# A change to a kernel

A Trainium2 kernel in raw Bass. Each change is traced through the code before it is run; then its result is given, and at the end why.

## The inputs

From the reference program:

~~~python
D_MODEL = 1024
BATCH = 1
SEQ = 2048
DEPTH = 1
D_MIX = D_MODEL
D_ATTN = D_MIX // 2
D_POOL = D_MIX - D_ATTN
HEAD_DIM = 64
N_Q_HEADS = D_ATTN // HEAD_DIM
N_KV_HEADS = 2
Q_PER_KV = N_Q_HEADS // N_KV_HEADS
D_KV = N_KV_HEADS * HEAD_DIM
WINDOW = 128
BLOCK = 128
N_BUCKETS = 32
MAX_DISTANCE = 128
POOL_WINDOWS = (2, 4, 8, 16)
N_POOL_GROUPS = len(POOL_WINDOWS)
POOL_GROUP = D_POOL // N_POOL_GROUPS
D_IN = 2 * D_ATTN + 2 * D_KV + 2 * D_POOL
EPS = 1e-6
NEG = -1e30
D_A = D_MODEL
D_B = D_MODEL
D_MIX_2 = D_A + D_B
N_GROUPS_A = 8
N_HEADS_B = 8
HEAD_DIM_B = D_B // N_HEADS_B
CHUNK = 128
SHORT_CONV = 3
FILTER_EMB = 33
FILTER_HIDDEN = 64
DECAY_TARGET = 1e-2
FAST_DECAY_PCT = 0.3
SLOW_DECAY_PCT = 1.5
D_IN_2 = 4 * D_A + 3 * D_B
_drawn_inputs = setup_inputs
def setup_inputs(seed=0):
    out = dict(first_inputs(seed))
    for name, value in second_inputs(seed + 1).items():
        if name != "x":
            out[name + "_2"] = value
    return out
def setup_inputs(seed=0):
    import zlib
    import numpy as np
    out = dict(_drawn_inputs(seed))
    spreads = {}
    factors = {'attn_sink': 8.0,
     'conv_b_2': 200.0,
     'filt_w1_2': 179.26,
     'filt_b1_2': 200.0,
     'filt_freq1_2': 200.0,
     'filt_w2_2': 168.854,
     'filt_b2_2': 200.0,
     'filt_freq2_2': 200.0,
     'filt_w3_2': 164.152,
     'filt_b3_2': 200.0,
     'filt_freq3_2': 200.0,
     'filt_w_out_2': 157.571,
     'sgu_norm_w_2': 11.095,
     'sgu_norm_b_2': 27.904,
     'sgu_b_2': 5.165,
     'conv_w_2': 2.972,
     'hyena_skip_2': 3.103}
    for name, (base, spread) in spreads.items():
        noise = np.random.default_rng([zlib.crc32(name.encode()), seed]).standard_normal(out[name].shape)
        drawn = base * np.exp(spread * noise) if base else spread * noise
        out[name] = __import__('jax').numpy.asarray(drawn.astype(out[name].dtype))
    for name, factor in factors.items():
        out[name] = (out[name] * factor).astype(out[name].dtype)
    return out
~~~

## The kernel

This version passes the check below. Parts that the changes do not touch are left out, as marked.

~~~python
import math
from contextlib import ExitStack
import concourse.bass as bass
import numpy as np
from concourse import mybir
F32 = mybir.dt.float32
F32R = mybir.dt.float32r
ALU = mybir.AluOpType
ACT = mybir.ActivationFunctionType
AX_X = mybir.AxisListType.X
P = 128
D = 1024
S = 2048
# ... lines 14 to 24 left out
PAD = 16
# ... lines 26 to 34 left out
HID = 64
def filter_row(eng, dst, src, rows, r, loaded):
    k, n = (0, 0) if r == 0 else ((r + 2) // 3, (r + 2) % 3)
    for half in range(2):
        row = bass.AP(src.tensor, (n * rows + k) * S + 1024 * half, [[0, HID], [1, 1024]])
        eng.dma_start(dst[HID * half:HID * half + HID], row).then_inc(loaded, 16)
# ... lines 41 to 53 left out
def filter_op(v, link, W, q, acc, bufs, rows, row_in, row_used):
# ... lines 55 to 67 left out
    elif m == 0:
        used(stt(total, row(3 * k - 2), w, acc, ALU.mult, ALU.add), 3 * k - 2)
    elif m == 1:
        link(v.tensor_tensor(back, total, acc, ALU.subtract))
    elif m == 2:
        link(v.tensor_tensor(miss, total, back, ALU.subtract))
    elif m == 3:
        link(v.tensor_tensor(miss, acc, miss, ALU.subtract))
    elif m == 4:
        link(stt(back, row(3 * k - 1), wh, back, ALU.mult, ALU.subtract))
    elif m == 5:
        link(stt(back, row(3 * k), wh, back, ALU.mult, ALU.add))
    elif m == 6:
        used(stt(back, row(3 * k - 1), wl, back, ALU.mult, ALU.add), 3 * k - 1)
    elif m == 7:
        used(stt(back, row(3 * k), wl, back, ALU.mult, ALU.add), 3 * k)
    elif m == 8:
        link(v.tensor_tensor(miss, miss, back, ALU.add))
    else:
        link(v.tensor_tensor(acc, total, miss, ALU.add))
def first_block(nc, A, M, HTH, HTL, PS, x1_d, h1_d, h2h_d, h2l_d):
    with ExitStack() as ctx:
        def sem(name):
            return ctx.enter_context(nc.semaphore(name))
# ... lines 92 to 94 left out
        def region(base, *dims):
            return region_of(M, base, *dims)
# ... lines 97 to 101 left out
        GA = region(8192, 4, S)
# ... lines 103 to 117 left out
        PU = region(16384, S + 2 * PAD)
# ... lines 119 to 132 left out
        WT = region(36643, HID)
# ... lines 134 to 139 left out
        PT = region(39936, 2, 4, P)
# ... lines 141 to 186 left out
        turn_of = {t[:2]: j for j, t in enumerate(turns1)}
        wslot = {t[:2]: j for j, t in enumerate(tiles1)}
# ... lines 189 to 231 left out
        def _(sp):
# ... lines 233 to 249 left out
            for half in range(2):
                p = slice(HID * half, HID * half + HID)
# ... lines 252 to 254 left out
            for j, (kind, g, e0) in enumerate(tiles1):
# ... lines 256 to 288 left out
            for half in range(2):
                p = slice(HID * half, HID * half + HID)
# ... lines 291 to 296 left out
        def _(g):
# ... lines 298 to 300 left out
            def rsqrt(dst, src, count, done, n=1):
                g.tensor_scalar(dst, src, 1.0 / count, EPS, ALU.mult, ALU.add).then_inc(pool_step, 1)
# ... lines 303 to 325 left out
        def _(s):
# ... lines 327 to 334 left out
            for j, (kind, g, _) in enumerate(turns1):
# ... lines 336 to 345 left out
                if kind == "u":
                    if g:
                        s.wait_ge(pool_y, g)
                    s.activation(PU[:, PAD:PAD + S], flat, ACT.Copy).then_inc(proj_evac, 1)
# ... lines 350 to 352 left out
                elif kind == "gp":
# ... lines 354 to 356 left out
                elif kind == "q":
                    s.activation(Q[:, g], flat, ACT.Copy).then_inc(proj_evac, 1)
                elif kind == "k":
                    s.activation(K[:, g], flat, ACT.Copy).then_inc(proj_evac, 1)
                elif kind == "v":
                    s.activation(V.rearrange("p a b -> p (a b)"), flat, ACT.Copy).then_inc(proj_evac, 1)
# ... lines 363 to 379 left out
            for st, (n, g) in enumerate(STEPS):
                for r in range(4):
# ... lines 382 to 387 left out
                    s.activation(PTB[:, r, 0:nk].rearrange("p a b -> p (a b)"), PS[:, 4 + r % 2, 0:P * nk],
                                 ACT.Copy).then_inc(pT_read, 1)
            def features_high(i):
# ... lines 391 to 393 left out
                s.activation(HTH[:, i % 2], HT2[:, i % 2], ACT.Copy).then_inc(hth_done, 1)
# ... lines 395 to 407 left out
        def _(v):
# ... lines 409 to 419 left out
            v.tensor_tensor(RELO[0:H, :], PS[0:H, 0, 0:REL], RELM[0:H, :], ALU.add).then_inc(rel_out, 1)
# ... lines 421 to 443 left out
            for g, w in enumerate(POOL_WINDOWS):
# ... lines 445 to 447 left out
                src, width, span = PU, S + 2 * PAD, 1
                bufs = [PA, PB]
                while span < w:
# ... lines 451 to 453 left out
                    link(v.tensor_tensor(dst[:, 0:width], src[:, 0:width], src[:, span:span + width], ALU.add))
                    src, span = dst, 2 * span
# ... lines 456 to 458 left out
                link(v.scalar_tensor_tensor(out=PY, in0=src[:, lo:lo + S], scalar=1.0 / w, in1=PU[:, PAD:PAD + S],
                                            op0=ALU.mult, op1=ALU.subtract))
                e = PAD // 2
                for side, at in ((0, 0), (1, S - e)):
                    link(v.tensor_tensor(PY[:, at:at + e], src[:, lo + at:lo + at + e], EDGE[:, g, e * side:e * side + e],
                                         ALU.mult))
                    ins = v.tensor_tensor(PY[:, at:at + e], PY[:, at:at + e], PU[:, PAD + at:PAD + at + e], ALU.subtract)
# ... lines 466 to 483 left out
            def softmax_in(st):
# ... lines 485 to 491 left out
                link_to(v.scalar_tensor_tensor(out=sc, in0=PS[:, 0:4, c0:c1], scalar=SCALE,
                                               in1=BIAS[:, 4 * g:4 * g + 4, c0:c1], op0=ALU.mult, op1=ALU.add),
# ... lines 494 to 501 left out
            def softmax_out(st):
# ... lines 503 to 506 left out
                link(v.tensor_tensor(sm[:, 2], sm[:, 2], sm[:, 3], ALU.add))
# ... lines 508 to 538 left out
            for i in range(NT):
# ... lines 540 to 548 left out
                v.tensor_tensor(X1[:, b], X1[:, b], XI[:, b], ALU.add).then_inc(x1_done, 1)
# ... lines 550 to 563 left out
        def _(t):
            def transposes(i, src, scaled, evac, done):
# ... lines 566 to 568 left out
                for k in range(KD):
                    ins = t.transpose(PS[:, 4 + 2 * (i % 2) + k // 4, P * (k % 4):P * (k % 4) + P],
                                      src[:, P * k:P * k + P], IDENT)
# ... lines 572 to 590 left out
            for j, (kind, g, _) in enumerate(turns1):
# ... lines 592 to 635 left out
            def values(st):
# ... lines 637 to 647 left out
                def product(r):
                    t.wait_ge(pT_read, 4 * st + r + 1)
                    lo = HD * (r % 2)
                    for x, kb in enumerate(ks):
# ... lines 652 to 674 left out
            for i in range(NT):
# ... lines 676 to 678 left out
                for half in range(2):
                    for k in range(KD):
                        src = GA[:, k, P * i:P * i + P] if k < 4 else PT[:, i % 2, k - 4]
                        ins = t.matmul(PS[:, 2 * (i % 2) + half, :], src,
# ... lines 683 to 710 left out
def first_layer(v, link, x, vec, bufs, first, last):
# ... lines 712 to 729 left out
    MUL, ADD, SUB = ALU.mult, ALU.add, ALU.subtract
# ... lines 731 to 839 left out
def second_inputs(nc, A, PS, behind, h1_d, h2h_d, h2l_d, vn_d, bi_d, u_d, gx_d, yb_d, h3_d):
    with ExitStack() as outer:
        def sem(name):
            return outer.enter_context(nc.semaphore(name))
# ... lines 844 to 848 left out
        def region(base, *dims):
            return region_of(MF, base, *dims)
# ... lines 851 to 855 left out
        W2 = region(10240, 3, HID)
        W3 = region(10432, HID)
        WT = region(10496, HID)
# ... lines 859 to 866 left out
        NB = region(10722, 2, 4)
# ... lines 868 to 875 left out
        at = [0]
        def row_load(eng, r):
            if r >= 4:
                eng.wait_ge(row_used, r - 3)
            filter_row(eng, ROWS[r % 4], h1_d, HID, r, row_in[r % 4])
        def filter_work(v, n):
# ... lines 882 to 885 left out
            for _ in range(min(n, OPS_OF(HID) - at[0])):
                filter_op(v, link, W2, at[0], ACC, (TOT, BACK, MISS), ROWS, row_in, row_used)
                at[0] += 1
        def rows_behind(sp, a, n):
            for q in range(a, min(a + n, OPS_OF(HID))):
                r = row_used_by(q)
                if r is not None and r + 4 < ROWS_OF(HID):
                    row_load(sp, r + 4)
            return min(a + n, OPS_OF(HID))
# ... lines 895 to 902 left out
        weights = [j for j, t in enumerate(tiles) if t[2] is not None]
        slot_of = {j: w for w, j in enumerate(weights)}
# ... lines 905 to 908 left out
        with ExitStack() as ctx:
# ... lines 910 to 930 left out
            def _(sp):
# ... lines 932 to 946 left out
                for half in range(2):
                    p = slice(HID * half, HID * half + HID)
# ... lines 949 to 984 left out
            def _(g):
                g.sem_clear(behind)
                g.memset(NEGH, -0.5).then_inc(pool_step, 1)
                for s in range(STEPS):
# ... lines 989 to 994 left out
                    g.tensor_scalar(RSTD[:, s % 2], MV[:, s % 2, :, 1], 1.0, EPS, ALU.mult, ALU.add).then_inc(pool_step, 1)
# ... lines 996 to 998 left out
            def _(s_):
                def values_high(c):
# ... lines 1001 to 1004 left out
                    s_.activation(WVH[:, 2 * q:2 * q + 2].rearrange("p k e -> p (k e)"), WR[:, c % 2], ACT.Copy).then_inc(wh_done, 1)
                for c in range(4):
                    values_high(c)
                for s in range(STEPS):
# ... lines 1009 to 1014 left out
                    for a in range(4):
                        s_.activation(CN[:, s % 2, P * a:P * a + P], PS[:, s % 6, P * a:P * a + P], ACT.Identity,
                                      bias=NB[:, s % 2, a:a + 1], scale=RSTD[:, s % 2, a:a + 1]).then_inc(vn_done, 1)
            @block.vector
            def _(v):
# ... lines 1020 to 1033 left out
                for s in range(STEPS):
                    if s == 6:
                        v.wait_ge(bias_mm, 2)
                        v.wait_ge(bias_in, 48)
                        for x in range(2):
                            v.tensor_tensor(BIA[:, 4 * x:4 * x + 4], PS[:, 6 + x, :].rearrange("p (a b) -> p a b", b=P),
                                            SGBA[:, 4 * x:4 * x + 4], ALU.add).then_inc(bias_done, 1)
# ... lines 1041 to 1059 left out
                    v.scalar_tensor_tensor(out=NB[:, s % 2], in0=MV[:, s % 2, :, 0], scalar=-1.0, in1=RSTD[:, s % 2],
# ... lines 1061 to 1087 left out
        with ExitStack() as ctx:
# ... lines 1089 to 1118 left out
            CONV = ("x0", "x1", "v")
# ... lines 1120 to 1128 left out
            def _(sp):
# ... lines 1130 to 1136 left out
                for j, (kind, n, _) in enumerate(tiles):
# ... lines 1138 to 1140 left out
                    elif kind == "hgate":
                        sp.wait_ge(gx_done, n + 1)
                        sp.dma_start(gx_d[n], AB[0]).then_inc(gx_stored, 16)
                    elif kind == "v":
# ... lines 1145 to 1172 left out
            def _(s):
                def weights_high(w):
                    s.wait_ge(wr_in[w % 2], wr_count(w))
                    s.activation(WH[:, w % 2].rearrange("p k e -> p (k e)"), WR[:, w % 2], ACT.Copy).then_inc(wh_done, 1)
                weights_high(0)
                weights_high(1)
                for j, (kind, n, _) in enumerate(tiles):
# ... lines 1180 to 1189 left out
                    elif kind == "third":
                        s.activation(L3[0], ps, ACT.Copy).then_inc(evac_done, 1)
                    elif kind == "hgate":
# ... lines 1193 to 1197 left out
                    elif kind in CONV:
                        which = CONV.index(kind)
                        w = CW[:, 8 * which + n]
# ... lines 1201 to 1205 left out
                        elif kind == "x1":
# ... lines 1207 to 1217 left out
            def _(v):
# ... lines 1219 to 1226 left out
                def outer_taps(which, n, j):
                    conv = 3 * n + which
                    ps = PS[:, 4 * (j % 2):4 * (j % 2) + 4, :].rearrange("p a b -> p (a b)")
                    dst = AB[CONV_AT[CONV[which]]]
                    w = CW[:, 8 * which + n]
                    v.wait_ge(evac_done, evacs_before(j) + 1)
                    v.scalar_tensor_tensor(out=dst[:, 1:S], in0=ps[:, 0:S - 1], scalar=w[:, 0:1], in1=dst[:, 1:S],
                                           op0=ALU.mult, op1=ALU.add).then_inc(tap_step, 1)
                    v.wait_ge(tap_step, conv + 1)
                    v.scalar_tensor_tensor(out=dst[:, 0:S - 1], in0=ps[:, 1:S], scalar=w[:, 2:3], in1=dst[:, 0:S - 1],
                                           op0=ALU.mult, op1=ALU.add).then_inc(taps_done, 1)
                    v.wait_ge(taps_done, conv + 1)
                def second_angle():
                    link(v.tensor_scalar(ACC, ACC, VEC[:, 2:3], VEC[:, 3:4], ALU.add, ALU.mult))
                    reduce_angle(link, v, ACC, MISS, TOT)
                    v.tensor_scalar(MISS, MISS, -3.1415925, 3.1415925, ALU.max, ALU.min).then_inc(arg2_done, 1)
                def third_angle(j):
                    v.wait_ge(evac_done, evacs_before(j) + 1)
                    link(v.tensor_scalar(L3[0], L3[0], VEC3[:, 0:1], VEC3[:, 1:2], ALU.add, ALU.mult))
# ... lines 1246 to 1250 left out
                for j, (kind, n, _) in enumerate(tiles):
# ... lines 1252 to 1256 left out
                    elif kind == "mix":
# ... lines 1258 to 1260 left out
                        v.scalar_tensor_tensor(out=psb, in0=psb, scalar=NW[:, n:n + 1], in1=BI.unsqueeze(1).to_broadcast([P, NT, P]),
                                               op0=ALU.mult, op1=ALU.add).then_inc(mix_biased, 1)
# ... lines 1263 to 1265 left out
                    elif kind in CONV:
# ... lines 1267 to 1269 left out
                    elif kind == "hgate":
                        v.wait_ge(evac_done, evacs_before(j) + 1)
                        v.tensor_tensor(AB[0], AB[0], AB[1], ALU.mult).then_inc(gx_done, 1)
                    elif kind == "third":
# ... lines 1274 to 1276 left out
                    if (kind, n) == ("x0", 6):
                        filter_work(v, OPS_OF(HID))
# ... lines 1279 to 1283 left out
            def _(t):
                def banks_free(j):
# ... lines 1286 to 1288 left out
                    elif kind == "mix":
                        t.wait_ge(sgu_done, n + 1)
                    elif kind in CONV:
                        t.wait_ge(taps_done, 3 * n + CONV.index(kind) + 1)
                    else:
                        t.wait_ge(evac_done, evacs_before(j) + 1)
                for j, (kind, n, _) in enumerate(tiles):
                    banks = 4 * (j % 2)
                    if j >= 2:
                        banks_free(j - 2)
                    if kind == "mix":
                        t.wait_ge(sgt_in, 16 * (n + 1))
                        for c in range(NTC):
                            q = 4 * n + c
                            t.wait_ge(vn_in[q % 2], 16 * (q // 2 + 1))
                            for i in range(4):
                                ins = t.matmul(PS[:, banks + c, P * i:P * i + P], VN[:, q % 2, i], SGT, start=True, stop=True)
                            ins.then_inc(vn_used, 1)
                        t.wait_ge(vn_used, 4 * n + 4)
                        t.sem_inc(tile_done, 1)
                        continue
                    if kind == "third":
                        t.wait_ge(h2_done, 1)
                        for side in range(2):
                            for c in range(NTC):
                                p = slice(HID * (c // 2), HID * (c // 2) + HID)
                                ins = t.matmul(PS[HID * side:HID * side + HID, banks + c, :], W3[p],
                                               MISS[p, TC * (c % 2):TC * (c % 2) + TC], start=True, stop=True)
                    else:
                        w = slot_of[j]
                        t.wait_ge(wl_done, NV + w + 1)
                        for c in range(NTC):
                            dst = PS[:, banks + c, :]
                            for k in range(KD):
                                wh, wl = WH[:, w % 2, k], WL[:, w % 2, k]
                                hh, hl = HH[:, 4 * c:4 * c + 4, k], HL[:, 4 * c:4 * c + 4, k]
                                t.matmul(dst, wh, hh, start=(k == 0), stop=False)
                                t.matmul(dst, wh, hl, start=False, stop=False)
                                ins = t.matmul(dst, wl, hh, start=False, stop=(k == KD - 1))
                    ins.then_inc(tile_done, 1)
SV_OPS = [0] * 8 + [3] * 24
OPS_BY = {"gate": 13, "u": 13, "mix": 6, "x0": 13, "hgate": 13, "x1": 13, "v": 13, "third": 0}
def reduce_angle(link, v, x, out, tmp):
    link(v.tensor_scalar(tmp, x, float(np.float32(0.5 / math.pi)), MAGIC, ALU.mult, ALU.add))
    link(v.tensor_scalar(tmp, tmp, MAGIC, None, ALU.subtract))
    for i, part in enumerate(TWO_PI):
        dst = out if i == len(TWO_PI) - 1 else x
        link(v.scalar_tensor_tensor(out=dst, in0=tmp, scalar=-part, in1=x, op0=ALU.mult, op1=ALU.add))
    two_pi = float(np.float32(2 * math.pi))
    link(v.tensor_scalar(tmp, out, math.pi, -two_pi, ALU.is_gt, ALU.mult))
    link(v.tensor_scalar(x, out, -math.pi, two_pi, ALU.is_lt, ALU.mult))
    link(v.tensor_tensor(out, out, tmp, ALU.add))
    link(v.tensor_tensor(out, out, x, ALU.add))
CH = 256
NCH = D // CH
def long_convolution(nc, A, M, PS, h3_d, gx_d, u_d, ya_d):
    with ExitStack() as ctx:
        def sem(name):
            return ctx.enter_context(nc.semaphore(name))
        def region(base, *dims):
            return region_of(M, base, *dims)
        STRIP = region(0, 32, 5 * HID)
        INV = region(10240, 32, P)
        KB = [14336, 22528]
        UB = 30720
        THIRD = region(H3_BASE, S)
        H3 = region(38912, S)
        UIN = region(40960, S)
        UI = region(46080, S)
# ... lines 1358 to 1365 stand in the diff
        IDENT = region(51712, P)
        AF = region(51840, P)
        AFU = region(51968, 2, P)
        AI = region(52224, HID)
        TNEG = region(52288, 32)
        SKIP = region(52320, KD)
        RL = region(52328, 2, 2)
        ONES = region(52332, 1)
        KABS = region(52400, 512)
        def by_bin(base):
            return M[:, base:base + 32 * CH].rearrange("p (a c y) -> p a y c", a=16, y=2)
        def by_channel(base):
            return M[:, base:base + 32 * CH].rearrange("p (a c y) -> p c a y", a=16, y=2)
        UTB, UTC = by_bin(UB), by_channel(UB)
# ... lines 1380 to 1387 stand in the diff
        h3_done = sem("h3_done")
        rl_done = sem("rl_done")
        pm_done = sem("pm_done")
        chunk_in = [sem("chunk_in%d" % i) for i in range(2)]
        kgen_done = sem("kgen_done")
        decay_done = sem("decay_done")
        k_weighted = sem("k_weighted")
        kabs_done = sem("kabs_done")
        kabs_added = sem("kabs_added")
        l1_done = sem("l1_done")
        l1_read = sem("l1_read")
        ak_done = sem("ak_done")
        kt_done = sem("kt_done")
        uin_in = sem("uin_in")
        utr_done = sem("utr_done")
# ... lines 1403 to 1408 stand in the diff
        inv_done = sem("inv_done")
        z_done = sem("z_done")
        it_done = sem("it_done")
        ia_done = sem("ia_done")
        yc_done = sem("yc_done")
        gu_in = sem("gu_in")
        gx_in = sem("gx_in")
        gx_used = sem("gx_used")
        skipped = sem("skipped")
        ya_done = sem("ya_done")
        ya_stored = sem("ya_stored")
        block = ctx.enter_context(nc.Block())
        @block.sync
        def _(sp):
            def chunk_constants(cc):
                c0 = CH * cc
                if cc >= 2:
                    sp.wait_ge(k_weighted, 16 * (cc - 1))
                for d in range(2):
                    sp.dma_start(WOC[HID * d:HID * d + HID, cc % 2],
                                 A["filt_w_out_2"][:, D * d + c0:D * d + c0 + CH]).then_inc(chunk_in[cc % 2], 16)
                sp.dma_start(DELTA[:, cc % 2], A["c_delta"][c0:c0 + CH].partition_broadcast(P)).then_inc(chunk_in[cc % 2], 16)
            def channels_in(ug):
                if ug:
                    sp.wait_ge(utr_done, 4 * ug)
                sp.dma_start(UIN, u_d[ug]).then_inc(uin_in, 16)
            def gate_in(ug):
                if ug:
                    sp.wait_ge(ya_stored, 16 * ug)
                sp.dma_start(GU, u_d[ug]).then_inc(gu_in, 16)
            def gate_half(n):
                ug, half = n // 2, n % 2
                if n:
                    sp.wait_ge(gx_used, n)
                sp.dma_start(GX, gx_d[ug][:, 1024 * half:1024 * half + 1024]).then_inc(gx_in, 16)
            sp.dma_start(THIRD[HID:P], h3_d[HID:P]).then_inc(h3_in, 16)
            sp.dma_start(H3[0:HID], h3_d[0:HID]).then_inc(h3_in, 16)
            for dst, name in ((TNEG, "c_tneg"), (AF, "c_fwd"), (AFU.rearrange("p a b -> p (a b)"), "c_fwd_u"), (AI, "c_inv"),
                              (SKIP, "hyena_skip_2"), (IDENT, "c_ident")):
                sp.dma_start(dst, A[name]).then_inc(const_in, 16)
            chunk_constants(0)
            channels_in(0)
            sp.dma_start(M[:, 0:14336], A["c_fft"]).then_inc(fc_in, 16)
            chunk_constants(1)
            channels_in(1)
            for cc in range(NCH):
                gate_in(2 * cc)
                gate_half(4 * cc)
                if cc + 1 < NCH:
                    if cc + 2 < NCH:
                        chunk_constants(cc + 2)
                    channels_in(2 * cc + 2)
                    channels_in(2 * cc + 3)
                gate_half(4 * cc + 1)
                sp.wait_ge(ya_done, 2 * cc + 1)
                sp.dma_start(ya_d[2 * cc], GU).then_inc(ya_stored, 16)
                gate_in(2 * cc + 1)
                gate_half(4 * cc + 2)
                gate_half(4 * cc + 3)
                sp.wait_ge(ya_done, 2 * cc + 2)
                sp.dma_start(ya_d[2 * cc + 1], GU).then_inc(ya_stored, 16)
            sp.wait_ge(ya_stored, 16 * 2 * NCH)
        @block.scalar
        def _(s):
            def decays(kq):
                cc, j = kq // 16, kq % 16
                if j == 0:
                    s.wait_ge(chunk_in[cc % 2], 48 * (cc // 2 + 1))
                if kq:
                    s.wait_ge(k_weighted, kq)
                for x in range(2):
                    s.activation(DEC[:, CH * x:CH * x + CH], DELTA[:, cc % 2], ACT.Exp,
                                 scale=TNEG[:, 2 * j + x:2 * j + x + 1]).then_inc(decay_done, 1)
            def absolute(kq):
                cc, j = kq // 16, kq % 16
                s.wait_ge(k_weighted, kq + 1)
                out = M[:, KB[cc % 2] + 512 * j:KB[cc % 2] + 512 * j + 512]
                if j == 0:
                    if cc:
                        s.wait_ge(l1_done, cc)
                    s.activation(KSUM, out, ACT.Abs).then_inc(kabs_done, 1)
                else:
                    s.wait_ge(kabs_added, 15 * cc + j - 1)
                    s.activation(KABS, out, ACT.Abs).then_inc(kabs_done, 1)
            def inputs_out(ug):
                for q in range(4):
                    n = 4 * ug + q
                    s.wait_ge(utr_done, n + 1)
                    if q == 0 and ug:
                        s.wait_ge(au_done, 8 * ug)
                    s.activation(UIP[:, 2 * q:2 * q + 2], PS[:, q % 2, :].rearrange("p (a y c) -> p a y c", a=2, y=2),
                                 ACT.Copy).then_inc(ui_done, 1)
            def skip(ug):
                s.wait_ge(gu_in, 16 * (ug + 1))
# ... lines 1503 to 1509 stand in the diff
                absolute(kq)
# ... lines 1511 to 1528 stand in the diff
                skip(2 * cc)
                if cc + 1 < NCH:
                    inputs_out(2 * cc + 3)
                skip(2 * cc + 1)
        @block.vector
        def _(v):
            v.memset(ONES, 1.0).then_inc(h3_done, 1)
            v.wait_ge(h3_in, 32)
            v.memset(H3[HID:P, 0:1], 0.0)
            v.tensor_copy(H3[HID:P, 1:S], THIRD[HID:P, S - 1:0:-1]).then_inc(h3_done, 1)
            v.wait_ge(h3_done, 2)
            def weighted(kq):
                cc, j = kq // 16, kq % 16
                v.wait_ge(kgen_done, kq + 1)
                v.wait_ge(decay_done, 2 * kq + 2)
# ... lines 1544 to 1550 stand in the diff
                    v.wait_ge(kabs_done, kq + 1)
                    v.tensor_tensor(KSUM, KSUM, KABS, ALU.add).then_inc(kabs_added, 1)
            def filter_turned(cc, groups):
                for g in groups:
                    n = 16 * cc + g
                    v.wait_ge(ak_done, n + 1)
                    v.transpose(KTC[cc % 2][:, 16 * g:16 * g + 16], PS[:, n % 4, :]).then_inc(kt_done, 1)
            def inputs_turned(ug):
                ct = ug % 2
                for g in range(4):
                    n = 4 * ug + g
                    v.wait_ge(au_done, 2 * n + 2)
                    if g == 0 and ct == 0 and ug:
                        v.wait_ge(it_done, 2 * ug)
                    v.transpose(UTC[:, P * ct + 32 * g:P * ct + 32 * g + 32],
                                PS[:, 2 * (g % 2):2 * (g % 2) + 2, :].rearrange("p x (c i) -> p c x i", i=16)).then_inc(ut_done, 1)
            def outputs_turned(ug):
                cc, ct = ug // 2, ug % 2
                v.wait_ge(z_done, 16 * cc + 16)
                for h in range(2):
                    c = P * ct + 64 * h
                    v.transpose(KTC[cc % 2][:, c:c + 64], UTC[:, c:c + 64]).then_inc(it_done, 1)
            def norm(cc):
                v.wait_ge(l1_done, cc + 1)
                for ct in range(2):
                    v.tensor_scalar(RL[:, cc % 2, ct:ct + 1], PS[:, 6 + ct, 0:1], 1e-6, None, ALU.add).then_inc(l1_read, 1)
                v.wait_ge(l1_read, 2 * cc + 2)
                v.reciprocal(RL[:, cc % 2], RL[:, cc % 2]).then_inc(rl_done, 1)
            def gate(ug):
                cc = ug // 2
                v.wait_ge(rl_done, cc + 1)
                v.wait_ge(skipped, ug + 1)
                gu = GU.rearrange("p (m i) -> p i m", i=32)
                for q in range(4):
                    v.wait_ge(ia_done, 4 * ug + q + 1)
                    v.scalar_tensor_tensor(out=gu[:, 8 * q:8 * q + 8], in0=PS[:, 4 + q, :].rearrange("p (i m) -> p i m", m=64),
                                           scalar=RL[:, cc % 2, ug % 2:ug % 2 + 1], in1=gu[:, 8 * q:8 * q + 8],
                                           op0=ALU.mult, op1=ALU.add).then_inc(yc_done, 1)
                v.wait_ge(yc_done, 4 * ug + 4)
                for half in range(2):
                    v.wait_ge(gx_in, 16 * (2 * ug + half + 1))
                    part = GU[:, 1024 * half:1024 * half + 1024]
                    ins = v.tensor_tensor(part, part, GX, ALU.mult).then_inc(gx_used, 1)
                v.wait_ge(gx_used, 2 * ug + 2)
                v.sem_inc(ya_done, 1)
            for kq in range(16):
                weighted(kq)
                if kq:
                    summed(kq - 1)
            summed(15)
            filter_turned(0, range(16))
            norm(0)
# ... lines 1603 to 1620 stand in the diff
                    filter_turned(cc + 1, range(0, 8))
                outputs_turned(2 * cc)
                if cc + 1 < NCH:
                    filter_turned(cc + 1, range(8, 16))
                    norm(cc + 1)
                outputs_turned(2 * cc + 1)
                gate(2 * cc)
                if cc + 1 < NCH:
                    inputs_turned(2 * cc + 2)
                gate(2 * cc + 1)
                if cc + 1 < NCH:
                    inputs_turned(2 * cc + 3)
        @block.tensor
        def _(t):
            t.wait_ge(const_in, 16 * 6)
            t.wait_ge(h3_done, 2)
            h3 = H3.rearrange("p (m i) -> p i m", i=32)
            u16 = UIN.rearrange("p (k i) -> p i k", i=16)
            def generate(kq):
# ... lines 1640 to 1646 stand in the diff
                if j == 0 and cc:
                    t.wait_ge(l1_read, 2 * cc)
# ... lines 1649 to 1662 stand in the diff
                        t.wait_ge(kt_done, n - 3)
                    t.matmul(PS[:, n % 4, :], AF, KTC[cc % 2][:, 16 * g:16 * g + 16], start=True, stop=True).then_inc(ak_done, 1)
                ksum = KSUM.rearrange("p (c x) -> p x c", x=2)
                for x in range(2):
                    for ct in range(2):
                        ins = t.matmul(PS[:, 6 + ct, 0:1], ksum[:, x, P * ct:P * ct + P], ONES, start=(x == 0), stop=(x == 1))
                ins.then_inc(l1_done, 1)
            def inputs_turn(ug):
                t.wait_ge(uin_in, 16 * (ug + 1))
                if ug % 2 == 0:
                    t.wait_ge(kt_done, 8 * ug + 16)
                else:
                    t.wait_ge(ut_done, 4 * ug)
                for q in range(4):
                    n = 4 * ug + q
                    if q >= 2:
                        t.wait_ge(ui_done, n - 1)
                    for r in range(4):
                        ins = t.transpose(PS[:, q % 2, P * r:P * r + P], u16[:, 4 * q + r], IDENT)
                    ins.then_inc(utr_done, 1)
            def inputs_first(ug):
                t.wait_ge(ui_done, 4 * ug + 4)
                for g in range(4):
                    n = 4 * ug + g
                    if g >= 2:
                        t.wait_ge(ut_done, n - 1)
                    for x in range(2):
                        t.matmul(PS[:, 2 * (g % 2) + x, :], AFU[:, x], UIC[:, 32 * g:32 * g + 32],
# ... lines 1691 to 1721 stand in the diff
                t.wait_ge(it_done, 2 * ug + 2)
                t.wait_ge(z_done, 16 * cc + 16)
                t.wait_ge(l1_read, 2 * cc + (4 if cc + 1 < NCH else 2))
                it = KTB[cc % 2]
                for q in range(4):
                    if ct:
                        t.wait_ge(yc_done, 4 * ug - 3 + q)
                    for x in range(8):
                        i = 8 * q + x
                        ins = t.matmul(PS[:, 4 + q, HID * x:HID * x + HID], it[:, i // 2, i % 2, P * ct:P * ct + P], AI,
                                       start=True, stop=True)
                    ins.then_inc(ia_done, 1)
            for kq in range(16):
                generate(kq)
            filter_first(0)
            inputs_turn(0)
            inputs_first(0)
            inputs_turn(1)
            inputs_first(1)
            t.wait_ge(fc_in, 16)
            for cc in range(NCH):
                second_stage(cc)
                if cc + 1 < NCH:
                    filter_first(cc + 1)
                    inputs_turn(2 * cc + 2)
                inverse_first(2 * cc)
                if cc + 1 < NCH:
                    inputs_first(2 * cc + 2)
                    inputs_turn(2 * cc + 3)
                inverse_first(2 * cc + 1)
                if cc + 1 < NCH:
                    inputs_first(2 * cc + 3)
def output(nc, A, PS, x1_d, ya_d, yb_d, out, o_stored):
    with ExitStack() as ctx:
        def sem(name):
            return ctx.enter_context(nc.semaphore(name))
        def sbuf(name, shape, dtype):
            return ctx.enter_context(nc.sbuf_tensor(name, [P] + shape, dtype))
        KY = 2 * KD
        SLOTS = 3
        WH = sbuf("WH", [KY, D], F32R)
        WL = sbuf("WL", [KY, D], F32R)
        YH = sbuf("YH", [2, KY, P], F32R)
        YL = sbuf("YL", [2, KY, P], F32R)
        YR = sbuf("YR", [2, KY, P], F32)
        WR = sbuf("WR", [SLOTS, D], F32)
        X1, JUNK = WR[:, 0:2], WR[:, 2]
        O = sbuf("O", [2, D], F32)
        GP = sbuf("GP", [D], F32)
        SSQ = sbuf("SSQ", [NT], F32)
        NEGH = sbuf("NEGH", [1], F32)
        const_in = sem("c4_in")
        wo_in = [sem("wo2_in%d" % k) for k in range(SLOTS)]
        wh_done = sem("wh_done")
        wl_done = sem("wl_done")
        yh_done = sem("yh_done")
        yl_done = sem("yl_done")
        y_in = [sem("y_in%d" % i) for i in range(2)]
        x1_in = [sem("x1_in%d" % i) for i in range(2)]
        mm_done = sem("mm4_done")
        ssq_done = sem("ssq4_done")
        pool_step = sem("pool4_step")
        rstd_done = sem("rstd4_done")
        scaled = sem("scaled4")
        o_done = sem("o_done")
        block = ctx.enter_context(nc.Block())
        @block.sync
        def _(sp):
            wr = A["w_out_2"].rearrange("(k p) e -> k p e", p=P)
            def features(i):
                for half, yd in enumerate((ya_d, yb_d)):
# ... lines 1793 to 1822 left out
        def _(g):
            g.memset(NEGH[:], -0.5).then_inc(pool_step, 1)
            for i in range(NT):
                g.wait_ge(ssq_done, i + 1)
                g.tensor_scalar(SSQ[:, i:i + 1], SSQ[:, i:i + 1], 1.0 / D, EPS, ALU.mult, ALU.add).then_inc(pool_step, 1)
# ... lines 1828 to 1830 left out
        def _(s):
            def features_high(i):
# ... lines 1833 to 1835 left out
                s.activation(YH[:, i % 2], YR[:, i % 2], ACT.Copy).then_inc(yh_done, 1)
            def weights_high(k):
                s.wait_ge(wo_in[k % SLOTS], 16 * (k // SLOTS + 1))
                s.activation(WH[:, k], WR[:, k % SLOTS], ACT.Copy).then_inc(wh_done, 1)
# ... lines 1840 to 1854 left out
        def _(v):
# ... lines 1856 to 1867 left out
            for i in range(NT):
# ... lines 1869 to 1879 left out
                v.tensor_tensor(O[:, b], O[:, b], X1[:, b], ALU.add).then_inc(o_done, 1)
# ... lines 1881 to 1904 left out
def build(nc, A, out):
    with ExitStack() as ctx:
        PS = ctx.enter_context(nc.psum_tensor("PS", [P, 8, 512], F32))
        x1_d = scratch(nc, "x1_scratch", (S, D))
        vn_d = scratch(nc, "vn_scratch", (S, D))
        h1_d = scratch(nc, "h1_scratch", (3, HID, S))
# ... lines 1911 to 1935 left out
def fft_constants():
# ... lines 1937 to 1952 left out
    strips, inverse = [], []
    for bb in range(32):
        re = np.zeros((2, 2, 32, 64))
        im = np.zeros((2, 2, 32, 64))
        if bb:
            ang = -2 * np.pi * n2[..., None] * (bb + 64 * k2) / N
# ... lines 1959 to 1969 left out
        if not bb:
# ... lines 1971 to 1973 left out
        inverse.append(np.linalg.inv(np.concatenate([re, im], 1)))
    f = np.float32
    second = np.concatenate([np.stack(strips, 1).reshape(P, -1), np.stack(inverse, 1).reshape(P, -1)], 1)
# ... lines 1977 to 1996 left out
def constants():
# ... lines 1998 to 2010 left out
    for x in range(2):
        c["c_fwd_u"][x::2, x] = c["c_fwd"][:HID]
    c["c_fwd_u"] = c["c_fwd_u"].reshape(P, 2 * P)
    d, m, i = np.meshgrid(np.arange(2), np.arange(64), np.arange(32), indexing="ij")
    at = 32 * m + i
    at = np.where(d == 1, (S - at) % S, at)
    c["c_tneg"] = np.ascontiguousarray(-pos[at].reshape(P, 32))
# ... lines 2018 to 2048 left out
~~~

## The check

Each version is built for the chip and then run in the instruction-level simulator with its race detector on. The run must end, and the outputs must be finite and agree with the reference within bounds. A version can fail by a data race, a semaphore race, a deadlock, NaN or inf, wrong values, a read of memory that it has not written, or a refusal by the build. The simulator fills memory that was never written with NaN and refuses most reads of bytes that still belong to an earlier tile. The race detector takes semaphore waits and drains, with what follows from them, as order. Queue order serves between TensorE's matmuls and transposes, except in the row-tile case below; on another engine it does not order a compute instruction's write after an earlier compute instruction's read, whatever the distance. It also counts as data races, when nothing orders them, two engines on one PSUM bank and 32-partition quadrant, reads included; two matmuls from different row tiles of one tiling mode into one bank and quadrant; and two Pool instructions in which different Q7 cores both read or both write the same 16 partitions, the cores being counted from each operand's start partition. A wait on an engine's compute instruction covers its earlier compute instructions. Most reads of SBUF or PSUM bytes last written under another tensor's name are refused, padding included.

## Change 1, to the kernel above

~~~diff
--- before.py
+++ after.py
@@ -1358,8 +1358,8 @@
         GU = region(43008, S)
         GX = region(45056, S // 2)
         DEC = region(48128, 512)
-        PM = region(48640, 512)
-        KS = region(49152, 2, 512)
+        PM = region(48640, 2, 512)
+        KS = region(46080, 2, 2, 512)
         KSUM = region(50176, 512)
         WOC = region(50688, 2, CH)
         DELTA = region(51200, 2, CH)
@@ -1380,8 +1380,8 @@
         KTB, KTC = [by_bin(b) for b in KB], [by_channel(b) for b in KB]
         UIC = UI.rearrange("p (a c y) -> p c a y", a=8, y=2)
         UIP = UI.rearrange("p (a c y) -> p a y c", a=8, y=2)
-        FORMS = ((3, "u"), (1, "u"), (2, "k"), (0, "k"))
-        NB = 32 * NCH
+        def sample_bank(kq):
+            return 6 + kq % 2 if kq < 16 else 7
         const_in = sem("c3_in")
         fc_in = sem("fc_in")
         h3_in = sem("h3_in")
@@ -1403,6 +1403,7 @@
         ui_done = sem("ui_done")
         au_done = sem("au_done")
         ut_done = sem("ut_done")
+        uk_done = sem("uk_done")
         b_done = sem("b_done")
         ks_done = sem("ks_done")
         y_done = sem("y_done")
@@ -1503,7 +1504,7 @@
                 s.activation(GU, GU, ACT.Copy, scale=SKIP[:, ug:ug + 1]).then_inc(skipped, 1)
             def inverse_out(n):
                 s.wait_ge(inv_done, n + 1)
-                s.activation(UTB[:, n % 16], PS[:, 4 + n % 2, :].rearrange("p (y c) -> p y c", y=2), ACT.Copy).then_inc(z_done, 1)
+                s.activation(UTB[:, n % 16], PS[:, 6, :].rearrange("p (y c) -> p y c", y=2), ACT.Copy).then_inc(z_done, 1)
             s.wait_ge(const_in, 16 * 6)
             for kq in range(16):
                 decays(kq)
@@ -1511,18 +1512,24 @@
             inputs_out(0)
             inputs_out(1)
             for cc in range(NCH):
-                for b in range(32):
-                    bb = 32 * cc + b
-                    s.wait_ge(b_done, bb + 1)
-                    if bb >= 2:
-                        s.wait_ge(y_done, bb - 1)
-                    s.activation(KS[:, bb % 2], PS[:, 2 * (bb % 2) + 1, :], ACT.Copy).then_inc(ks_done, 1)
-                    if b % 2 and b > 2:
-                        inverse_out(16 * cc + b // 2 - 1)
-                    if b % 2 == 0 and cc + 1 < NCH:
-                        decays(16 * cc + 16 + b // 2)
-                    if b % 2 and cc + 1 < NCH:
-                        absolute(16 * cc + 16 + b // 2)
+                for p in range(16):
+                    n = 16 * cc + p
+                    bank = 3 * (n % 2)
+                    s.wait_ge(uk_done, n + 1)
+                    if n >= 2:
+                        s.wait_ge(pm_done, n - 1)
+                    for to in range(2):
+                        s.activation(KS[HID * to:HID * to + HID, n % 2, :, CH:2 * CH],
+                                     PS[HID - HID * to:P - HID * to, bank:bank + 2, 0:CH], ACT.Copy).then_inc(ks_done, 1)
+                    s.wait_ge(b_done, n + 1)
+                    s.activation(KS[:, n % 2, :, 0:CH], PS[:, bank + 2, :].rearrange("p (y c) -> p y c", y=2),
+                                 ACT.Copy).then_inc(ks_done, 1)
+                    if cc + 1 < NCH:
+                        decays(n + 16)
+                    if p:
+                        inverse_out(n - 1)
+                    if cc + 1 < NCH:
+                        absolute(n + 16)
                 inverse_out(16 * cc + 15)
                 if cc + 1 < NCH:
                     inputs_out(2 * cc + 2)
@@ -1544,7 +1551,7 @@
                 if j == 0 and cc >= 2:
                     v.wait_ge(ia_done, 8 * (cc - 1))
                 out = M[:, KB[cc % 2] + 512 * j:KB[cc % 2] + 512 * j + 512]
-                v.tensor_tensor(out.rearrange("p (c x) -> p x c", x=2), PS[:, 6 + kq % 2, :].rearrange("p (x c) -> p x c", x=2),
+                v.tensor_tensor(out.rearrange("p (c x) -> p x c", x=2), PS[:, sample_bank(kq), :].rearrange("p (x c) -> p x c", x=2),
                                 DEC.rearrange("p (x c) -> p x c", x=2), ALU.mult).then_inc(k_weighted, 1)
             def summed(kq):
                 if kq % 16:
@@ -1603,18 +1610,19 @@
             inputs_turned(0)
             inputs_turned(1)
             for cc in range(NCH):
-                for b in range(32):
-                    bb = 32 * cc + b
-                    v.wait_ge(ks_done, bb + 1)
-                    if bb:
-                        v.wait_ge(y_done, bb)
-                    v.tensor_tensor(PM, PS[:, 2 * (bb % 2), :], KS[:, bb % 2], ALU.mult).then_inc(pm_done, 1)
-                    v.wait_ge(pm_done, bb + 1)
-                    v.tensor_tensor(UTB[:, b // 2, b % 2], PM[:, 0:CH], PM[:, CH:2 * CH], ALU.add).then_inc(y_done, 1)
-                    if b % 2 == 0 and cc + 1 < NCH:
-                        weighted(16 * cc + 16 + b // 2)
-                        if b:
-                            summed(16 * cc + 15 + b // 2)
+                for p in range(16):
+                    n = 16 * cc + p
+                    bank = 3 * (n % 2)
+                    v.wait_ge(ks_done, 3 * n + 3)
+                    if n:
+                        v.wait_ge(y_done, n)
+                    v.tensor_tensor(PM, PS[:, bank:bank + 2, :], KS[:, n % 2], ALU.mult).then_inc(pm_done, 1)
+                    v.wait_ge(pm_done, n + 1)
+                    v.tensor_tensor(UTB[:, p], PM[:, :, 0:CH], PM[:, :, CH:2 * CH], ALU.add).then_inc(y_done, 1)
+                    if cc + 1 < NCH:
+                        weighted(n + 16)
+                        if p:
+                            summed(n + 15)
                 if cc + 1 < NCH:
                     summed(16 * cc + 31)
                 if cc + 1 < NCH:
@@ -1640,7 +1648,9 @@
                 cc, j = kq // 16, kq % 16
                 if j == 0:
                     t.wait_ge(chunk_in[cc % 2], 48 * (cc // 2 + 1))
-                if kq >= 2:
+                if kq >= 16:
+                    t.wait_ge(k_weighted, kq)
+                elif kq >= 2:
                     t.wait_ge(k_weighted, kq - 1)
                 if j == 0 and cc >= 2:
                     t.wait_ge(yc_done, 8 * (cc - 1))
@@ -1649,14 +1659,15 @@
                 for x in range(2):
                     for d in range(2):
                         p = slice(HID * d, HID * d + HID)
-                        ins = t.matmul(PS[p, 6 + kq % 2, CH * x:CH * x + CH], h3[p, 2 * j + x], WOC[p, cc % 2],
+                        ins = t.matmul(PS[p, sample_bank(kq), CH * x:CH * x + CH], h3[p, 2 * j + x], WOC[p, cc % 2],
                                        start=True, stop=True)
                 ins.then_inc(kgen_done, 1)
             def filter_first(cc):
                 t.wait_ge(k_weighted, 16 * cc + 16)
                 t.wait_ge(kabs_added, 15 * cc + 15)
                 if cc:
-                    t.wait_ge(y_done, 32 * cc)
+                    t.wait_ge(y_done, 16 * cc)
+                    t.wait_ge(z_done, 16 * cc)
                 for g in range(16):
                     n = 16 * cc + g
                     if g >= 4:
@@ -1691,31 +1702,42 @@
                                  start=True, stop=True).then_inc(au_done, 1)
             def inverse(n):
                 bp = n % 16
-                t.wait_ge(y_done, 2 * n + 2)
-                if n >= 2:
-                    t.wait_ge(z_done, n - 1)
-                if bp == 0 and n:
-                    t.wait_ge(yc_done, n // 2)
+                t.wait_ge(y_done, n + 1)
+                if n:
+                    t.wait_ge(z_done, n)
+                if bp == 0:
+                    t.wait_ge(l1_read, n // 8 + 2)
+                    if n:
+                        t.wait_ge(yc_done, n // 2)
                 for x in range(2):
-                    ins = t.matmul(PS[:, 4 + n % 2, CH * x:CH * x + CH], INV[:, 2 * bp + x], UTB[:, bp, x],
+                    ins = t.matmul(PS[:, 6, CH * x:CH * x + CH], INV[:, 2 * bp + x], UTB[:, bp, x],
                                    start=True, stop=True)
                 ins.then_inc(inv_done, 1)
             def second_stage(cc):
                 t.wait_ge(kt_done, 16 * cc + 16)
                 t.wait_ge(ut_done, 8 * cc + 8)
-                for b in range(32):
-                    bb = 32 * cc + b
-                    if bb >= 2:
-                        t.wait_ge(y_done, bb - 1)
-                    for m, (strip, which) in enumerate(FORMS):
-                        src = (UTB if which == "u" else KTB[cc % 2])[:, b // 2, b % 2]
-                        ins = t.matmul(PS[:, 2 * (bb % 2) + m // 2, CH * (m % 2):CH * (m % 2) + CH],
-                                       STRIP[:, b, HID * strip:HID * strip + P], src, start=True, stop=True)
+                for p in range(16):
+                    n = 16 * cc + p
+                    bank = 3 * (n % 2)
+                    def form(strip, x, src, at, bank):
+                        return t.matmul(PS[:, bank, at:at + CH], STRIP[:, 2 * p + x, HID * strip:HID * strip + P], src[:, p, x],
+                                        start=True, stop=True)
+                    if n >= 2:
+                        t.wait_ge(pm_done, n - 1)
+                    if p == 1 and cc:
+                        t.wait_ge(yc_done, 8 * cc)
+                    for x in range(2):
+                        form(3, x, UTB, 0, bank + x)
+                    for x in range(2):
+                        ins = form(0, x, KTB[cc % 2], CH, bank + x)
+                    ins.then_inc(uk_done, 1)
+                    for x in range(2):
+                        ins = form(2, x, KTB[cc % 2], CH * x, bank + 2)
                     ins.then_inc(b_done, 1)
-                    if b % 2 and b > 2:
-                        inverse(16 * cc + b // 2 - 1)
-                    if b % 2 == 0 and cc + 1 < NCH:
-                        generate(16 * cc + 16 + b // 2)
+                    if p:
+                        inverse(n - 1)
+                    if cc + 1 < NCH:
+                        generate(n + 16)
                 inverse(16 * cc + 15)
             def inverse_first(ug):
                 cc, ct = ug // 2, ug % 2
~~~

### Trace

1. Hunks, in order.
 - Regions: `PM` grows to (2,512), words 48640..49663. `KS` moves to 46080..48127, the bytes of `UI = region(46080, S)`.
 - `FORMS` and `NB` go. `sample_bank` gives 6/7 for kq<16, else 7. New semaphore `uk_done`.
 - Scalar: `inverse_out` reads bank 6 only. The loop runs over 16 pairs, with two half-swapped copies and one plain copy into `KS`, so `ks_done` rises 3 per pair.
 - Vector: `weighted` reads `sample_bank`. One multiply and one add per pair, `pm_done` and `y_done` 1 per pair.
 - Tensor: `generate` waits and bank; `filter_first` waits `y_done` 16cc and `z_done` 16cc; `inverse` uses bank 6; `second_stage` uses banks 0–2 or 3–5.

2. Space and names. `PM` ends at 49664, below `KSUM` at 50176. `KS` is 2·2·512 = 2048 words and ends exactly at `DEC` 48128. All are views of `M`, so the name stays the same. No printed use of `NB` or `FORMS` remains in this function.

3. Does the first `KS` write hit `UI` still being read? The scalar engine waits `uk_done` n+1. The tensor engine issues those forms after `inputs_first(1)` and after `t.wait_ge(ut_done, 8 * cc + 8)`, which follows `au_done`. For n=16 the same holds with `ut_done` 16. Conversely, `inputs_out(2cc+2)` overwrites `KS` after `inverse_out(16cc+15)`. That waits `inv_done` 16cc+16, which follows `y_done` 16cc+16, hence the last multiply. Both directions are ordered.

4. `KS` slots: writing pair n waits `pm_done` n-1, which is the multiply of pair n-2, the same slot. `PM`: multiply n waits `y_done` n, the add of n-1. The add waits `pm_done` n+1. Pair 0 has no earlier reader.

5. PSUM in the pair loop. n=0 uses banks 0,1,2 and n=1 uses 3,4,5. Scalar reads banks 0,1 after `uk_done` 1 while tensor writes bank 2: different banks. It reads bank 2 after `b_done` 1. Vector reads banks 0,1 only after `ks_done` 3, all three scalar reads. n=2 reuses bank 0 after `pm_done` 1, which covers those reads too. The PSUM collision rule of the Trainium skill's PSUM page, by bank and quadrant, is met here.

6. Entry with cc=1. Bank 0–3 readers after the pairs of chunk 0 are `ut_done`, `kt_done` and, for banks 0 and 1, `ui_done`, all waited. Banks 4,5 were read by `gate(1)`; p=1 waits `yc_done` 8, equal to 4·2. Bank 7 at p=0: `generate(32)` has kq-cc 2 and waits `yc_done` 8·(2-1)=8. Bank 6: `inverse(16)` waits `yc_done` 8, `z_done` 16 and `l1_read` 16//8+2=4, which is what `norm(1)` brings.

7. Single-buffered bank 7: `generate(17)` waits `k_weighted` 17, the read of 16. `generate(16)` waits 16 and `l1_read` 2. Single-buffered bank 6: `inverse(n)` waits `z_done` n. `filter_first(1)` writes sums into banks 6,7 after `k_weighted` 32 and `z_done` 16. `inverse_first(0)` uses banks 4–7 after `z_done` 16 and `l1_read` 4, and `z_done` covers the pair reads of 4,5. In the last chunk bank 7 was last read by `gate(5)`, covered by `yc_done` 24 in `inverse(48)`.

8. Deadlock, p=0: tensor forms, then `generate(16)`; scalar copies, `decays(16)` on `k_weighted` 16, then `absolute(16)` on 17. Vector multiplies, adds, then `weighted(16)` on `kgen_done` 17 and `decay_done` 34. All have producers ahead. p=1: tensor `inverse(0)` needs `y_done` 1; `generate(17)` needs `k_weighted` 17. Scalar `inverse_out(0)` needs `inv_done` 1 and precedes `absolute(17)`. p=2: `inverse(1)` needs `z_done` 1, given at scalar p=1. `absolute(18)` needs `kabs_added` 16, from `summed(17)` at vector p=2. p=15: `absolute(31)` needs 15+14=29, from `summed(30)` in the same trip; `summed(31)` follows the loop and gives 30, which `filter_first(1)` needs. Last chunk: no generate, only inverses; `inverse(63)` needs `y_done` 64. No cycle.

9. `UTB[:, p]` is overwritten by the add. Its readers are the two strip-3 forms, before `uk_done`. `inverse_out` overwrites it after `inv_done`. `KTB[cc % 2]` is not the half that `weighted` fills.

10. Operands: copies take [64,2,256] from partitions 64..127 to 0..63 and back, starts 0 and 64, fp32. The Trainium skill's SBUF page takes an operand's partitions from dim 0, one row per step, which these satisfy. Multiply has one PSUM input. Each matmul writes 256 columns in one bank.

11. Values. Call the five 64-wide blocks c0..c4. Formerly top = c3u·c2k + c1u·c0k and bottom = c4u·c3k + c2u·c1k. Now the second factor is half-swapped strip 3: top = c3u·c2k + c4u·c0k, bottom = c4u·c3k + c3u·c1k. Equality needs c1=c4 and c2=c3. For a complex product the blocks are -im, im, re, re, im, and that holds.

12. Is it so for bin class 0, where the zero and Nyquist frequencies are real? Packing as c = D,D,0,N,N would serve the old form but break the new one: top becomes Nu·Dk. Packing half sum a and half difference b as b,b,a,a,b serves both. The body of `if not bb:` is left out, so this stays undecided. The diff leaves the constants alone.

13. Weighing: every traced order closes, and no cycle appears. The riskiest new access is `KS` over `UI`, closed by `t.wait_ge(ut_done, 8 * cc + 8)` ahead of `uk_done`, and back by `inv_done`. The one remaining exposure is wrong values through the hidden rows of bin class 0. The forecast leans to a pass, with wrong values as the alternative.

Verdict before the run: it passes the check (chance of passing: 66 in 100).

### Result

The version passed the check. It also gave the right result on a Trainium2 chip.

## Why change 1 passed

A near version failed with a data race:

~~~text
PsumBankConflict: PSUM bank conflict (core 0): Activation READ(PS) and the earlier PE WRITE(PS) both use PSUM bank 0, partitions 64-95, and nothing orders them: the earlier instruction is PE instruction #7762 and engine Activation is only synchronized with PE instructions through #7761.
Prior Instruction I-18326 :  PE Matmult out=[dt.float32@PS_set+256:[[4096, 128], [1, 256]]] in=[dt.float32@M3_set+14336:[[53000, 128], [2, 256]], dt.float32@M3_set:[[53000, 128], [1, 128]]] start_tensor_calc=True stop_tensor_calc=True tile_size=(128, 128) tile_position=(0, 0) 
[cut]
~~~

From that version to this one (the hunks that bear on the fault; 2 others are left out):

~~~diff
--- before.py
+++ after.py
@@ -1516,12 +1516,13 @@
                     n = 16 * cc + p
                     bank = 3 * (n % 2)
-                    s.wait_ge(kr_done, n + 1)
+                    s.wait_ge(uk_done, n + 1)
                     if n >= 2:
                         s.wait_ge(pm_done, n - 1)
-                    s.activation(KS[:, n % 2, :, 0:CH], PS[:, bank + 2, :].rearrange("p (y c) -> p y c", y=2), ACT.Copy)
                     for to in range(2):
-                        ins = s.activation(KS[HID * to:HID * to + HID, n % 2, :, CH:2 * CH],
-                                           PS[HID - HID * to:P - HID * to, bank:bank + 2, 0:CH], ACT.Copy)
-                    ins.then_inc(ks_done, 1)
+                        s.activation(KS[HID * to:HID * to + HID, n % 2, :, CH:2 * CH],
+                                     PS[HID - HID * to:P - HID * to, bank:bank + 2, 0:CH], ACT.Copy).then_inc(ks_done, 1)
+                    s.wait_ge(b_done, n + 1)
+                    s.activation(KS[:, n % 2, :, 0:CH], PS[:, bank + 2, :].rearrange("p (y c) -> p y c", y=2),
+                                 ACT.Copy).then_inc(ks_done, 1)
                     if cc + 1 < NCH:
                         decays(n + 16)
@@ -1730,8 +1730,8 @@
                         form(3, x, UTB, 0, bank + x)
                     for x in range(2):
+                        ins = form(0, x, KTB[cc % 2], CH, bank + x)
+                    ins.then_inc(uk_done, 1)
+                    for x in range(2):
                         ins = form(2, x, KTB[cc % 2], CH * x, bank + 2)
-                    ins.then_inc(kr_done, 1)
-                    for x in range(2):
-                        ins = form(0, x, KTB[cc % 2], CH, bank + x)
                     ins.then_inc(b_done, 1)
                     if p:
~~~

The easiest place to break is the scalar engine's early read of banks `bank` and `bank+1` while the tensor engine is still working on the same pair. It wants only columns 0:CH, the strip-3 results, but strip 0 writes columns from CH in the same banks. Here `uk_done` is attached after the `form(0, x, KTB[cc % 2], CH, bank + x)` pair, and only strip 2 into `bank + 2` follows. That bank is read after `s.wait_ge(b_done, n + 1)`.

The near version issued strip 2 right after strip 3, raised `kr_done` there, and issued strip 0 afterwards. Its message shows this. PE #7762 writes `PS_set+256`, 256 columns, with moving data at `M3_set+14336` (`KB[0]`) and weights at `M3_set`: form 0, x=0, of pair 0. Activation is synchronized only through #7761, likely the strip-2 matmul carrying `kr_done`. The reader is likely the `to == 0` half copy, which reads partitions 64 to 127 of bank 0.

The deciding rule is in the message and the Trainium skill's PSUM page: two engines on one bank and quadrant need an order, even at disjoint columns. The page calls this a hardware error; the near version on a chip is not run. The passing version also gave the right result on a chip.

The trace in hindsight. The forecast was right. Step 5 decided it: scalar reads banks 0 and 1 after `uk_done` 1 while only bank 2 is being written, and bank 2 waits for `b_done` 1. Step 12 rested on the left-out body of `if not bb:`. The result settles that doubt: the rows of bin class 0 also serve the half-swapped product, since the values agreed in the simulator and on the chip. The block pattern assumed in step 11 for the other classes was also taken from unprinted constants, and it is borne out in the same way.

To carry over. When a change lets a second engine read part of a PSUM bank early, check that the awaited increment follows every matmul into that bank and quadrant for the round, including those to columns the reader does not touch.
